# A change to a kernel

A Trainium2 kernel in raw Bass. Each change is traced through the code before it is run; then its result is given, and at the end why.

## The inputs

From the reference program:

~~~python
D_MODEL = 1024
BATCH = 1
SEQ = 512
DEPTH = 1
GRID_W = 64
NA_HEADS = 8
NA_HEAD_DIM = 64
NA_WIDTH = NA_HEADS * NA_HEAD_DIM
NA_WIN_ROWS = 8
NA_WIN_COLS = 16
DIFF_HEADS = 4
DIFF_HEAD_DIM = 64
DIFF_V_DIM = 2 * DIFF_HEAD_DIM
DIFF_QK = DIFF_HEADS * 2 * DIFF_HEAD_DIM
DIFF_WIDTH = DIFF_HEADS * DIFF_V_DIM
MIX_WIDTH = NA_WIDTH + DIFF_WIDTH
IN_WIDTH = 3 * NA_WIDTH + 2 * DIFF_QK + DIFF_WIDTH
IN_SPLITS = (NA_WIDTH, 2 * NA_WIDTH, 3 * NA_WIDTH, 3 * NA_WIDTH + DIFF_QK, 3 * NA_WIDTH + 2 * DIFF_QK)
ATTN_BLOCK = 128
T5_BUCKETS = 32
T5_MAX_DIST = 128
PEER_HEADS = 8
PEER_NKEYS = 128
PEER_N = PEER_NKEYS * PEER_NKEYS
PEER_DKEY = 256
PEER_TOPK = 16
PEER_CHUNK = 128
LN_EPS = 1e-5
DN_ALPHA = (2.0 * DEPTH) ** 0.25
DN_BETA = (8.0 * DEPTH) ** -0.25
NEG_BIG = -1e30
kernel_name = "hybrid_natten_diffattn_peer_encoder"
_drawn_inputs = setup_inputs
def setup_inputs(seed: int = 0) -> dict:
    key = jax.random.key(seed)
    ks = jax.random.split(key, 24)
    nrm = jax.random.normal
    f32 = jnp.float32
    d = D_MODEL
    return {
        "x": nrm(ks[0], (BATCH, SEQ, d), f32),
        "c": nrm(ks[1], (BATCH, d), f32),
        "w_ada": nrm(ks[2], (DEPTH, d, 6 * d), f32) * (0.2 * d ** -0.5),
        "b_ada": nrm(ks[3], (DEPTH, 6 * d), f32) * 0.01,
        "w_in": nrm(ks[4], (DEPTH, d, IN_WIDTH), f32) * d ** -0.5,
        "w_out": nrm(ks[5], (DEPTH, MIX_WIDTH, d), f32) * (MIX_WIDTH ** -0.5 * DN_BETA),
        "na_rpb": nrm(ks[6], (DEPTH, NA_HEADS, 2 * NA_WIN_ROWS - 1, 2 * NA_WIN_COLS - 1), f32) * 0.1,
        "t5_bias": nrm(ks[7], (T5_BUCKETS, DIFF_HEADS), f32) * 0.1,
        "lambda_q1": nrm(ks[8], (DEPTH, DIFF_HEAD_DIM), f32) * 0.1,
        "lambda_k1": nrm(ks[9], (DEPTH, DIFF_HEAD_DIM), f32) * 0.1,
        "lambda_q2": nrm(ks[10], (DEPTH, DIFF_HEAD_DIM), f32) * 0.1,
        "lambda_k2": nrm(ks[11], (DEPTH, DIFF_HEAD_DIM), f32) * 0.1,
        "diff_subln": 1.0 + 0.02 * nrm(ks[12], (DEPTH, DIFF_V_DIM), f32),
        "ln1_g": 1.0 + 0.02 * nrm(ks[13], (DEPTH, d), f32),
        "ln1_b": 0.02 * nrm(ks[14], (DEPTH, d), f32),
        "w_query": nrm(ks[15], (DEPTH, d, PEER_HEADS * PEER_DKEY), f32) * d ** -0.5,
        "sub_keys": nrm(ks[16], (DEPTH, 2, PEER_NKEYS, PEER_DKEY // 2), f32) * (PEER_DKEY // 2) ** -0.5,
        "expert_down": nrm(ks[17], (DEPTH, PEER_N, d), f32) * d ** -0.5,
        "expert_up": nrm(ks[18], (DEPTH, PEER_N, d), f32) * DN_BETA,
        "ln2_g": 1.0 + 0.02 * nrm(ks[19], (DEPTH, d), f32),
        "ln2_b": 0.02 * nrm(ks[20], (DEPTH, d), f32),
    }
def setup_inputs(seed=0):
    import zlib
    import numpy as np
    out = dict(_drawn_inputs(seed))
    spreads = {}
    factors = {'na_rpb': 2.71,
     'lambda_k1': 4.971,
     'lambda_q2': 5.427,
     'diff_subln': 2.797,
     'ln2_g': 2.835,
     'ln2_b': 2.949}
    for name, (base, spread) in spreads.items():
        noise = np.random.default_rng([zlib.crc32(name.encode()), seed]).standard_normal(out[name].shape)
        drawn = base * np.exp(spread * noise) if base else spread * noise
        out[name] = __import__('jax').numpy.asarray(drawn.astype(out[name].dtype))
    for name, factor in factors.items():
        out[name] = (out[name] * factor).astype(out[name].dtype)
    return out
~~~

## The kernel

This version passes the check below. Parts that the changes do not touch are left out, as marked.

~~~python
import math
from contextlib import ExitStack
import numpy as np
import concourse.bass as bass
from concourse import mybir
F32 = mybir.dt.float32
U32 = mybir.dt.uint32
ALU = mybir.AluOpType
ACT = mybir.ActivationFunctionType
AX_X = mybir.AxisListType.X
P = 128
D = 1024
SEQ = 512
TILES = SEQ // P
KB = D // P
HALF = 512
GRID_W = 64
GRID_H = SEQ // GRID_W
NA_HEADS, DH = 8, 64
WIN_ROWS, WIN_COLS = 8, 16
RPB_R, RPB_C = 2 * WIN_ROWS - 1, 2 * WIN_COLS - 1
DIFF_HEADS = 4
T5_BUCKETS, T5_MAX_DIST = 32, 128
PEER_HEADS, NKEYS, TOPK = 8, 128, 16
LN_EPS = 1e-5
ALPHA = 2.0 ** 0.25
LAMBDA_INIT = 0.8 - 0.6 * math.exp(-0.0)
NEG_BIG = -1e30
REMOVED = -3.4e38
T5_SPAN = SEQ + 3 * P
BANKS = 8
WSLOTS = 5
ADA_CHUNKS, IN_CHUNKS = 12, 6
ADA_FIRST = 4
STREAM = [("ada", i) for i in range(ADA_FIRST)]
# ... lines 36 to 38 left out
CHUNKS = len(STREAM)
ATT = [(t, h) for t in range(TILES) for h in range(NA_HEADS + DIFF_HEADS)]
NA_BIAS_SLOT = [0, 1]
T5_SLOT = 2
OUT_SLOT = [3, 4]
QUERY_SLOT = [0, 1, 2, 3]
DOWN_SLOTS, UP_SLOTS = 8, 16
HEADS = TILES * PEER_HEADS
LAG = 4
def maps_of(a):
    return 1 if ATT[a][1] < NA_HEADS else 2
# ... lines 50 to 72 left out
GROUPS = phase_a_groups()
INDEX = {g: i for i, g in enumerate(GROUPS)}
ON_DVE = ("ada", "scores", "values", "out")
def evacuated(g):
    on_dve = GROUPS[g][0] in ON_DVE
    return on_dve, sum((GROUPS[i][0] in ON_DVE) == on_dve for i in range(g + 1))
LAST_PROJ = INDEX[("proj", (STREAM.index(("proj", IN_CHUNKS - 1)), IN_CHUNKS - 1, 3))]
LAST_ADA = INDEX[("ada", (CHUNKS - 1, ADA_CHUNKS - 1, 0))]
EVAC = [evacuated(g) for g in range(len(GROUPS))]
MAPS_BEFORE = [sum(maps_of(b) for b in range(a)) for a in range(len(ATT) + 1)]
DIFFS_BEFORE = [sum(maps_of(b) == 2 for b in range(a)) for a in range(len(ATT) + 1)]
def build(nc, x, c, w_ada, b_ada, w_in, w_out, na_rpb, t5_bias, lambda_q1, lambda_k1, lambda_q2,
# ... lines 85 to 87 left out
    with ctx:
        def sb(name, shape, dt=F32):
            return ctx.enter_context(nc.sbuf_tensor(name, shape, dt))
        def sem(name):
            return ctx.enter_context(nc.semaphore(name))
        x_sb = sb("x_sb", [P, TILES, D])
# ... lines 94 to 96 left out
        key_scores = big[:, at:at + 8192].rearrange("p (h n) -> p h n", h=TILES * PEER_HEADS)
        ln_tmp = big[:, at:at + 2 * D].rearrange("p (a d) -> p a d", a=2)
        region_h = big[:, at + 2 * D:at + 2 * D + KB * SEQ]
        misc = big[:, at + 2 * D + KB * SEQ:at + 2 * D + KB * SEQ + 4096]
        region_qw = big[:, 0:region_q + region_w]
        region_v = sb("region_v", [P, TILES, D])
        mods = sb("mods", [P, 4, D])
        ident = sb("ident", [P, P])
        keys_t = sb("keys_t", [P, 2, NKEYS])
        subln = sb("subln", [P, P])
        expert_idx = sb("expert_idx", [P, TILES * PEER_HEADS * TOPK], U32)
        weights = sb("weights", [P, TILES * PEER_HEADS * TOPK])
        small = sb("small", [P, 64])
        stats = sb("stats", [P, 2, 6])
        h_t = region_h[:, :].rearrange("p (k s) -> p k s", k=KB)
        mixed = region_h[:, :].rearrange("p (t d) -> p t d", t=TILES)
        t5_stage = region_h[:, :].rearrange("p (h j) -> p h j", h=DIFF_HEADS)
        ln2_rows = mods[:, 1:3, :]
# ... lines 115 to 128 left out
        t5_bias_sb = w_flat[T5_SLOT][:, 0:DIFF_HEADS * T5_SPAN].rearrange("p (h j) -> p h j", h=DIFF_HEADS)
        downs = [region_qw[:, i * D:(i + 1) * D] for i in range(4)] + [w_flat[4][:, i * D:(i + 1) * D] for i in range(4)]
        ups = region_qw[:, region_q:region_q + UP_SLOTS * D].rearrange("p (r d) -> p r d", d=D)
        zeros = region_qw[:, 7168:7168 + HALF]
        diag = region_qw[:, 7680:8192].rearrange("p (r m) -> p r m", r=4)
        na_place_sb = mods[0:T5_BUCKETS, :, :].rearrange("p t d -> p (t d)")
        v_sb = region_v
        u_sb = region_v
# ... lines 137 to 145 left out
        best_v = misc[:, 2368:2384]
# ... lines 147 to 149 left out
        found = misc[:, 2656:2688].rearrange("p (a k) -> p a k", a=2)
        best_j = misc[:, 2688:2704].bitcast(U32)
        gate_exps = misc[:, 2816:2848].rearrange("p (r k) -> p r k", r=2)
        gate_arg = misc[:, 2848:2880].rearrange("p (r k) -> p r k", r=2)
        cand = misc[:, 2944:3200]
        match = misc[:, 3200:3712].rearrange("p (a k e) -> p a k e", a=2, k=TOPK)
        iota16 = sb("iota16", [P, TOPK])
        dots = misc[:, 3712:3744].rearrange("p (r k) -> p r k", r=2)
        acts = misc[:, 3744:3776].rearrange("p (r k) -> p r k", r=2)
        slot_w = misc[:, 3776:3808].rearrange("p (r k) -> p r k", r=2)
        gate_sum = misc[:, 3808:3810]
# ... lines 161 to 166 left out
        mean_var = small[:, 34:36]
        var4 = small[:, 36:40]
        rstd4 = small[:, 40:44]
        neg_half = small[:, 44:48]
        neg_lambda = small[:, 48:49]
        lam = small[:, 49:51]
        inv_o = small[:, 51:52]
        row_max = small[:, 52:58]
        lam_in = ln_tmp[:, 0, 0:4 * DH].rearrange("p (a d) -> p a d", a=4)
        bank = [ctx.enter_context(nc.psum_tensor(f"bank{i}", [P, HALF], F32)) for i in range(BANKS)]
        na_scr = nc.dram_tensor("na_scr", [GRID_W * NA_HEADS * RPB_R * GRID_W], F32, kind="Internal")
        t5_scr = nc.dram_tensor("t5_scr", [DIFF_HEADS * P * (D + 1)], F32, kind="Internal")
# ... lines 179 to 185 left out
        act_evac = sem("act_evac")
# ... lines 187 to 208 left out
        max_ready = sem("max_ready")
        ada_summed = sem("ada_summed")
        idx_ready = sem("idx_ready")
        gate_ready = sem("gate_ready")
        pool_paced = sem("pool_paced")
        dve_paced = sem("dve_paced")
        down_idx_copied = sem("down_idx_copied")
        up_idx_copied = sem("up_idx_copied")
        down_in = [sem(f"down_in{i}") for i in range(DOWN_SLOTS)]
        up_in = [sem(f"up_in{i}") for i in range(UP_SLOTS)]
        down_free = sem("down_free")
        up_free = sem("up_free")
        act_done = sem("act_done")
        weight_done = sem("weight_done")
        weight_copied = sem("weight_copied")
        diag_done = sem("diag_done")
        slot_summed = sem("slot_summed")
        zero_set = sem("zero_set")
        tile_summed = sem("tile_summed")
        sum_read = sem("sum_read")
        var2_ready = sem("var2_ready")
        sqrt_done = sem("sqrt_done")
        y_ready = sem("y_ready")
        stored = sem("stored")
# ... lines 233 to 237 left out
        def _(sp):
            sp.dma_start(x_sb[:, :, :], x[0].rearrange("(t p) d -> p t d", p=P)).then_inc(x_in, 16)
            sp.dma_start(c_col, c.rearrange("a (k p) -> p (a k)", p=P), allow_slow_non_contiguous=True).then_inc(tables_in, 16)
            sp.dma_start(na_place_sb, na_place).then_inc(tables_in, 16)
            sp.dma_start(t5_place_sb, t5_place).then_inc(tables_in, 16)
            sp.dma_start(t5_lhs, t5_bias).then_inc(tables_in, 16)
            sp.dma_start(keys_nat, sub_keys[0].rearrange("a n k -> n a k")).then_inc(tables_in, 16)
            sp.wait_ge(ones_set, 1)
            sp.dma_start(rpb_t[0:RPB_C, :], na_rpb[0].rearrange("h r c -> c (h r)"), allow_slow_non_contiguous=True).then_inc(rpb_in, 16)
            for i, v in enumerate((lambda_q1, lambda_k1, lambda_q2, lambda_k2)):
                sp.dma_start(lam_in[:, i, :], v[0].partition_broadcast(P)).then_inc(rows_in, 16)
# ... lines 249 to 251 left out
            def chunk_used(n):
                kind, i = STREAM[n]
                if kind == "ada":
                    sp.wait_ge(ada_summed, i + 1)
                else:
                    sp.wait_ge(pe_group, INDEX[("proj", (n, i, 3))] + 1)
            def load_chunk(n):
                kind, i = STREAM[n]
                src = (w_ada if kind == "ada" else w_in)[0, :, i * HALF:(i + 1) * HALF]
                if n >= WSLOTS:
                    chunk_used(n - WSLOTS)
                sp.dma_start(w_slot[n % WSLOTS], src.rearrange("(k p) n -> p k n", p=P))\
                  .then_inc(w_in_slot[n % WSLOTS], 16)
# ... lines 265 to 279 left out
            def load_na_bias(t):
                for half in range(2):
                    r = 2 * t + half
                    sp.dma_start(w_flat[NA_BIAS_SLOT[t % 2]][64 * half:64 * half + 64, :].rearrange("p (h s) -> p h s", h=NA_HEADS),
                                 bass.AP(na_scr, (WIN_ROWS - 1 - r) * GRID_W,
                                         [[NA_HEADS * RPB_R * GRID_W, GRID_W], [RPB_R * GRID_W, NA_HEADS],
                                          [1, SEQ]])).then_inc(na_bias_in[t % 2], 16)
# ... lines 287 to 323 left out
        def _(pool):
            steps = [0]
            def link(ins):
                steps[0] += 1
                ins.then_inc(pool_step, 1)
                pool.wait_ge(pool_step, steps[0])
            nc.gpsimd.memset(rpb_t, 1.0).then_inc(ones_set, 1)
            link(nc.gpsimd.memset(ident[:, :], 0.0))
            nc.gpsimd.affine_select(out=ident[:, :], in_=ident[:, :], compare_op=ALU.not_equal, fill=1.0,
                                    base=0, pattern=[[-1, P]], channel_multiplier=1).then_inc(consts, 1)
            nc.gpsimd.iota(iota16[:, :], [[1, TOPK]], base=0, channel_multiplier=0,
                           allow_small_or_imprecise_dtypes=True).then_inc(consts, 1)
            link(nc.gpsimd.memset(neg_half, -0.5))
            n = 0
            for width in [1] * TILES + [DIFF_HEADS] * TILES + [1] * (2 * TILES):
                pool.wait_ge(var_ready, n + 1)
                link(nc.gpsimd.tensor_scalar(var4[:, 0:width], var4[:, 0:width], LN_EPS, None, ALU.add))
                nc.gpsimd.tensor_tensor(rstd4[:, 0:width], var4[:, 0:width], neg_half[:, 0:width],
                                        ALU.pow).then_inc(rstd_ready, 1)
                n += 1
            def gather_downs(head, k):
                pool.wait_ge(idx_ready, head + 1)
                nc.gpsimd.tensor_copy(cur_idx[:, k, :], expert_idx[:, bass.ds(head * TOPK, TOPK)])\
                  .then_inc(down_idx_copied, 1)
                pool.wait_ge(down_idx_copied, head + 1)
                for j in range(TOPK):
                    if j % 4 == 0:
                        pool.wait_ge(down_free, head * TOPK + j + 4)
                        pool.sem_inc(pool_paced, 1)
                    nc.gpsimd.indirect_dma_start(
                        downs[j % DOWN_SLOTS], None, expert_down[0],
                        bass.IndirectOffsetOnAxis(cur_idx[:, k, j:j + 1], 0)).then_inc(down_in[j % DOWN_SLOTS], 16)
            def gather_ups(head, k):
                nc.gpsimd.tensor_copy(cur_idx[:, 2 + k, :], expert_idx[:, bass.ds(head * TOPK, TOPK)])\
                  .then_inc(up_idx_copied, 1)
                pool.wait_ge(up_idx_copied, head + 1)
                for j in range(TOPK):
                    if j % 4 == 0:
                        pool.wait_ge(up_free, head * TOPK + j + 4)
                        pool.sem_inc(pool_paced, 1)
                    nc.gpsimd.indirect_dma_start(
                        ups[:, j, :], None, expert_up[0],
                        bass.IndirectOffsetOnAxis(cur_idx[:, 2 + k, j:j + 1], 0)).then_inc(up_in[j], 16)
            with pool.Fori(0, LAG // 2) as pair:
                for k in range(2):
                    gather_downs(pair * 2 + k, k)
            with pool.Fori(0, (HEADS - LAG) // 2) as pair:
                for k in range(2):
                    gather_downs(pair * 2 + k + LAG, k)
                    gather_ups(pair * 2 + k, k)
            with pool.Fori((HEADS - LAG) // 2, HEADS // 2) as pair:
                for k in range(2):
                    gather_ups(pair * 2 + k, k)
        @block.tensor
        def _(pe):
            def product(ps, pairs):
                last = None
                for i, (a, b) in enumerate(pairs):
                    last = nc.tensor.matmul(ps, a, b, start=(i == 0), stop=(i == len(pairs) - 1))
                return last
# ... lines 384 to 386 left out
            for g, (kind, args) in enumerate(GROUPS):
# ... lines 388 to 461 left out
                elif kind == "u_t":
                    t, s = args
                    pe.wait_ge(u_ready, t + 1)
                    for i in range(4):
                        k = 4 * s + i
                        last = nc.tensor.transpose(ps[:, i * P:(i + 1) * P], u_sb[:, t, k * P:(k + 1) * P], ident[:, :])
                elif kind == "query":
                    t, b = args
                    slot = QUERY_SLOT[b]
                    if b == 0:
                        pe.wait_ge(act_evac, EVAC[INDEX[("u_t", (t, 1))]][1])
                    if t == 0:
                        pe.wait_ge(w_in_slot[slot], 16 * 5)
                    for i in range(4):
                        last = product(ps[:, i * P:(i + 1) * P],
                                       [(w_slot[slot][:, k, i * P:(i + 1) * P], u_t[:, k, :]) for k in range(KB)])
                elif kind == "key_scores":
                    t, b = args
                    pe.wait_ge(act_evac, EVAC[INDEX[("query", (t, b))]][1])
                    for i in range(4):
                        last = nc.tensor.matmul(ps[:, i * P:(i + 1) * P], query_t[:, 4 * b + i, :],
                                                keys_t[:, i % 2, :], start=True, stop=True)
                last.then_inc(pe_group, 1)
            pe.wait_ge(pe_group, len(GROUPS))
            pe.sem_inc(up_free, UP_SLOTS)
            pe.wait_ge(zero_set, 1)
            pe.wait_ge(act_evac, EVAC[-1][1])
            with pe.Fori(0, TILES) as t:
                pe.wait_ge(sum_read, t + 1)
                for s in range(2):
                    nc.tensor.matmul(bank[s][:, :], zeros[:, 0:P], zeros, start=True, stop=False)
                with pe.Fori(0, PEER_HEADS // 2) as pair:
                    for k in range(2):
                        for j in range(TOPK):
                            at = (t * (PEER_HEADS // 2) + pair) * 2 * TOPK + k * TOPK + j
                            pe.wait_ge(diag_done, at + 1)
                            pe.wait_ge(up_in[j], ((t * (PEER_HEADS // 2) + pair) * 2 + k + 1) * 16)
                            for s in range(2):
                                last = nc.tensor.matmul(bank[s][:, :], diag[:, j % 4, :],
# ... lines 501 to 503 left out
                for s in range(2):
                    last = nc.tensor.matmul(bank[s][:, :], zeros[:, 0:P], zeros, start=False, stop=True)
                last.then_inc(tile_summed, 1)
        @block.scalar
        def _(act):
            act.wait_ge(tables_in, 80)
            nc.scalar.activation(c_exp, c_col, ACT.Exp, scale=-1.0).then_inc(c_exp_done, 1)
            act.wait_ge(lam_sum, 2)
            nc.scalar.activation(lam, lam, ACT.Exp).then_inc(lam_exp, 1)
            for g, (kind, args) in enumerate(GROUPS):
                ps = bank[g % BANKS]
# ... lines 515 to 541 left out
                elif kind == "proj":
                    _, which, b = args
                    if (which, b) == (0, 0):
                        act.wait_ge(na_written, 16)
                    if which % 3 == 2:
                        dst = v_sb[:, b, (which // 3) * HALF:(which // 3 + 1) * HALF]
# ... lines 548 to 563 left out
                elif kind == "key_scores":
                    t, b = args
                    at = t * PEER_HEADS + 2 * b
                    if (t, b) == (0, 0):
                        act.wait_ge(u_ready, TILES)
                    dst = key_scores[:, at:at + 2, :].rearrange("p h n -> p (h n)")
                nc.scalar.activation(dst, ps if kind in ("keys_t", "na_table", "h_t") else ps[:, :], ACT.Copy, scale=scale).then_inc(act_evac, 1)
            def front(head, k):
                act.wait_ge(gate_ready, head + 1)
                nc.scalar.activation(gate_exps[:, k, :], gate_arg[:, k, :], ACT.Exp,
                                     accum_out=gate_sum[:, k:k + 1]).then_inc(act_done, 1)
                act.wait_ge(down_free, (head + 1) * TOPK + DOWN_SLOTS)
                nc.scalar.activation(acts[:, k, :], dots[:, k, :], ACT.Gelu).then_inc(act_done, 1)
            def diagonals(head, k):
                act.wait_ge(weight_done, head + 1)
                nc.scalar.activation(slot_w[:, k, :], weights[:, bass.ds(head * TOPK, TOPK)], ACT.Copy)\
                  .then_inc(weight_copied, 1)
                act.wait_ge(weight_copied, head + 1)
                for j in range(TOPK):
                    act.wait_ge(up_free, head * TOPK + j + UP_SLOTS - 4 + 1)
                    nc.scalar.activation(diag[:, j % 4, :], ident[:, :], ACT.Copy,
                                         scale=slot_w[:, k, j:j + 1]).then_inc(diag_done, 1)
            def finish_tile(t):
                act.wait_ge(var2_ready, t + 1)
                nc.scalar.activation(rstd4[:, 0:1], mean_var[:, 1:2], ACT.Sqrt, bias=var4[:, 0:1]).then_inc(sqrt_done, 1)
            with act.Fori(0, LAG // 2) as pair:
                for k in range(2):
                    front(pair * 2 + k, k)
            with act.Fori(0, TILES - 1) as t:
                with act.Fori(0, PEER_HEADS // 2) as pair:
                    for k in range(2):
                        head = t * PEER_HEADS + pair * 2 + k
                        front(head + LAG, k)
                        diagonals(head, k)
                finish_tile(t)
            with act.Fori((HEADS - PEER_HEADS) // 2, (HEADS - LAG) // 2) as pair:
                for k in range(2):
                    front(pair * 2 + k + LAG, k)
                    diagonals(pair * 2 + k, k)
            with act.Fori((HEADS - LAG) // 2, HEADS // 2) as pair:
                for k in range(2):
                    diagonals(pair * 2 + k, k)
            finish_tile(TILES - 1)
        @block.vector
        def _(dve):
            v = nc.vector
            steps = [0]
            norms = [0]
            def link(ins):
                steps[0] += 1
                ins.then_inc(dve_step, 1)
                dve.wait_ge(dve_step, steps[0])
            def statistics(src):
                for s in range(2):
                    last = v.bn_stats(stats[:, s, :], src[:, s * HALF:(s + 1) * HALF])
                link(last)
                link(v.bn_aggr(mean_var, stats[:, :, :]))
            def rsqrt_var(width):
                norms[0] += 1
                dve.wait_ge(rstd_ready, norms[0])
            def normalise(dst, src):
                statistics(src)
                v.tensor_copy(var4[:, 0:1], mean_var[:, 1:2]).then_inc(var_ready, 1)
                rsqrt_var(1)
                link(v.tensor_scalar(dst, src, mean_var[:, 0:1], rstd4[:, 0:1], ALU.subtract, ALU.mult))
            v.memset(ones, 1.0)
            dve.wait_ge(tables_in, 80)
            v.tensor_copy(t5_rep, t5_lhs.unsqueeze(2).to_broadcast([T5_BUCKETS, DIFF_HEADS, P])).then_inc(c_ready, 2)
            dve.wait_ge(c_exp_done, 1)
            link(v.tensor_scalar_add(c_exp, c_exp, 1.0))
# ... lines 634 to 750 left out
            def step(base, ins):
                local[0] += 1
                ins.then_inc(dve_step, 1)
                dve.wait_ge(dve_step, base + local[0])
            def step_alone(base, ins):
                step(base, ins)
                dve.sem_inc(dve_paced, 1)
            def choose_head(base, at):
                local[0] = 0
                step_alone(base, v.tensor_copy(head_scores, key_scores_of(at)))
                for a in range(2):
                    s = head_scores[:, a, :]
                    step_alone(base, v.max(top_v[:, a, 0:8], s))
                    step_alone(base, v.max_index(top_i[:, a, 0:8], top_v[:, a, 0:8], s))
                    step_alone(base, v.match_replace(s, top_v[:, a, 0:8], s, REMOVED))
                    step_alone(base, v.max(top_v[:, a, 8:16], s))
                    step_alone(base, v.max_index(top_i[:, a, 8:16], top_v[:, a, 8:16], s))
                step_alone(base, v.tensor_tensor(cand.rearrange("p (i j) -> p i j", i=TOPK),
                                           top_v[:, 0, :].unsqueeze(2).to_broadcast([P, TOPK, TOPK]),
                                           top_v[:, 1, :].unsqueeze(1).to_broadcast([P, TOPK, TOPK]), ALU.add))
                step_alone(base, v.max(best_v[:, 0:8], cand))
                step_alone(base, v.max_index(best_j[:, 0:8], best_v[:, 0:8], cand))
                step_alone(base, v.match_replace(cand, best_v[:, 0:8], cand, REMOVED))
                step_alone(base, v.max(best_v[:, 8:16], cand))
                step_alone(base, v.max_index(best_j[:, 8:16], best_v[:, 8:16], cand))
                v.tensor_scalar(best_ju[:, 0, :], best_j, 4, None, ALU.logical_shift_right)
                v.tensor_scalar(best_ju[:, 1, :], best_j, 15, None, ALU.bitwise_and)
                step(base, v.tensor_copy(top_if, top_i))
                step(base, v.tensor_copy(best_jf, best_ju))
                step(base, v.tensor_tensor(match.rearrange("p a k e -> p (a k) e"),
                                           best_jf.rearrange("p a k -> p (a k)").unsqueeze(2)
                                           .to_broadcast([P, 2 * TOPK, TOPK]),
                                           iota16[:, :].unsqueeze(1).to_broadcast([P, 2 * TOPK, TOPK]), ALU.is_equal))
                step(base, v.tensor_tensor(match, match, top_if.unsqueeze(2).to_broadcast([P, 2, TOPK, TOPK]), ALU.mult))
                step(base, v.tensor_reduce(found, match, AX_X, ALU.add))
                v.scalar_tensor_tensor(out=expert_idx[:, at * TOPK:(at + 1) * TOPK] if isinstance(at, int)
                                       else expert_idx[:, bass.ds(at * TOPK, TOPK)],
                                       in0=found[:, 0, :], scalar=float(NKEYS), in1=found[:, 1, :],
                                       op0=ALU.mult, op1=ALU.add).then_inc(idx_ready, 1)
            def key_scores_of(at):
                return key_scores[:, bass.ds(at, 1), :].rearrange("p h (a n) -> p (h a) n", a=2)
            def choose(head, k, base):
                choose_head(base, head)
                step(base, v.tensor_tensor(gate_arg[:, k, :], best_v, best_v[:, 0:1].to_broadcast([P, TOPK]),
                                           ALU.subtract))
                dve.sem_inc(gate_ready, 1)
                assert local[0] == CHOOSE_STEPS
            def dots_and_weights(pair, tile, base, choose_last=True):
                u_row = u_sb[:, tile, :] if isinstance(tile, int) else \
                    u_sb[:, bass.ds(tile, 1), :].rearrange("p a d -> p (a d)")
                v.tensor_copy(u_cur, u_row).then_inc(dve_step, 1)
                dve.wait_ge(dve_step, base + 1)
                dve.sem_inc(dve_paced, 1)
                base = base + 1
                for k in range(2):
                    head = pair * 2 + k
                    for j in range(TOPK):
                        slot = j % DOWN_SLOTS
                        dve.wait_ge(down_in[slot], (head * 2 + j // DOWN_SLOTS + 1) * 16)
                        v.tensor_tensor_reduce(out=downs[slot], in0=downs[slot], in1=u_cur, scale=1.0,
                                               scalar=0.0, op0=ALU.mult, op1=ALU.add,
                                               accum_out=dots[:, k, j:j + 1]).then_inc(down_free, 1)
                    if k == 0 or choose_last:
                        choose(head + 1, 1 - k, base)
                        base = base + CHOOSE_STEPS
                    dve.wait_ge(act_done, (head + 1) * 2)
                    local[0] = 0
                    step(base, v.reciprocal(gate_sum[:, k:k + 1], gate_sum[:, k:k + 1]))
                    base = base + 1
                    v.scalar_tensor_tensor(out=weights[:, head * TOPK:(head + 1) * TOPK] if isinstance(head, int)
                                           else weights[:, bass.ds(head * TOPK, TOPK)], in0=gate_exps[:, k, :],
                                           scalar=gate_sum[:, k:k + 1], in1=acts[:, k, :],
                                           op0=ALU.mult, op1=ALU.mult).then_inc(weight_done, 1)
            dve.wait_ge(consts, 2)
            dve.wait_ge(act_evac, EVAC[INDEX[("key_scores", (0, 0))]][1])
            v.memset(zeros, 0.0).then_inc(zero_set, 1)
            v.memset(var4[:, 0:1], LN_EPS)
            dve.sem_inc(sum_read, 1)
            dve.sem_inc(down_free, DOWN_SLOTS)
            first = steps[0]
            choose(0, 0, first)
            dve.wait_ge(act_evac, EVAC[INDEX[("key_scores", (0, 3))]][1])
            def finish_tile(t, base):
                local[0] = 0
                y = ln_tmp[:, 0, :]
                dve.wait_ge(tile_summed, t + 1)
                for s in range(2):
                    last = v.tensor_tensor(y[:, s * HALF:(s + 1) * HALF], bank[s][:, :],
                                           mods[:, 3, s * HALF:(s + 1) * HALF], ALU.mult)
                last.then_inc(sum_read, 1)
                dve.wait_ge(sum_read, t + 2)
                step(base, v.scalar_tensor_tensor(out=y, in0=x_sb[:, bass.ds(t, 1), :].rearrange("p a d -> p (a d)"),
                                                  scalar=ALPHA, in1=y, op0=ALU.mult, op1=ALU.add))
                for s in range(2):
                    last = v.bn_stats(stats[:, s, :], y[:, s * HALF:(s + 1) * HALF])
                step(base, last)
                dve.sem_inc(dve_paced, 1)
                v.bn_aggr(mean_var, stats[:, :, :]).then_inc(var2_ready, 1)
                dve.wait_ge(sqrt_done, t + 1)
                step(base, v.reciprocal(rstd4[:, 1:2], rstd4[:, 0:1]))
                step(base, v.tensor_scalar(y, y, mean_var[:, 0:1], rstd4[:, 1:2], ALU.subtract, ALU.mult))
                step(base, v.tensor_tensor(y, y, ln2_rows[:, 0, :], ALU.mult))
                assert local[0] == NORM_STEPS
                dve.wait_ge(y_free, t + 1)
                v.tensor_tensor(ln_tmp[:, 1, :], y, ln2_rows[:, 1, :], ALU.add).then_inc(y_ready, 1)
            first += CHOOSE_STEPS
            with dve.Fori(0, LAG // 2) as pair:
                dots_and_weights(pair, 0, first + pair * PAIR_STEPS)
            first += LAG // 2 * PAIR_STEPS
            dve.wait_ge(ln2_in, 32)
            dve.wait_ge(act_evac, EVAC[INDEX[("key_scores", (TILES - 1, 3))]][1])
            pairs = PEER_HEADS // 2
            with dve.Fori(0, TILES - 1) as t:
                base = first + t * TILE_STEPS
                with dve.Fori(0, (PEER_HEADS - LAG) // 2) as pair:
                    dots_and_weights(t * pairs + pair + LAG // 2, t, base + pair * PAIR_STEPS)
                base = base + (PEER_HEADS - LAG) // 2 * PAIR_STEPS
                with dve.Fori(0, LAG // 2) as pair:
                    dots_and_weights((t + 1) * pairs + pair, t + 1, base + pair * PAIR_STEPS)
                finish_tile(t, base + LAG // 2 * PAIR_STEPS)
            first += (TILES - 1) * TILE_STEPS
            with dve.Fori(0, (PEER_HEADS - LAG) // 2 - 1) as pair:
                dots_and_weights(pair + (TILES - 1) * pairs + LAG // 2, TILES - 1, first + pair * PAIR_STEPS)
            first += ((PEER_HEADS - LAG) // 2 - 1) * PAIR_STEPS
            dots_and_weights(HEADS // 2 - 1, TILES - 1, first, choose_last=False)
            finish_tile(TILES - 1, first + PAIR_STEPS - CHOOSE_STEPS)
CHOOSE_STEPS, NORM_STEPS = 23, 5
PAIR_STEPS = 1 + 2 * (CHOOSE_STEPS + 1)
TILE_STEPS = PEER_HEADS // 2 * PAIR_STEPS + NORM_STEPS
def finish_maps(v, dve, link, a, row_inv, row_sum, exp_done, neg_lambda, probs, diff_done):
    lo = (a % 3) * 2
    n = maps_of(a)
    dve.wait_ge(exp_done, MAPS_BEFORE[a + 1])
    link(v.reciprocal(row_inv[:, lo:lo + n], row_sum[:, lo:lo + n]))
    if n == 2:
        link(v.tensor_tensor(row_inv[:, lo + 1:lo + 2], row_inv[:, lo + 1:lo + 2], neg_lambda, ALU.mult))
        link(v.tensor_scalar(probs[:, a % 3, 1, :], probs[:, a % 3, 1, :], row_inv[:, lo + 1:lo + 2], None, ALU.mult))
        v.scalar_tensor_tensor(out=probs[:, a % 3, 0, :], in0=probs[:, a % 3, 0, :], scalar=row_inv[:, lo:lo + 1],
                               in1=probs[:, a % 3, 1, :], op0=ALU.mult, op1=ALU.add).then_inc(diff_done, 1)
def na_placement():
    col = np.arange(GRID_W)
    start = np.clip(col - WIN_COLS // 2, 0, GRID_W - WIN_COLS)
    valid = (col[None] >= start[:, None]) & (col[None] < start[:, None] + WIN_COLS)
    off = np.clip(col[None] - col[:, None], -(WIN_COLS - 1), WIN_COLS - 1) + WIN_COLS - 1
    place = np.zeros((T5_BUCKETS, GRID_W, GRID_W), np.float32)
    for o in range(RPB_C):
        place[o] = (off == o) & valid
    place[RPB_C] = np.where(valid, 0.0, NEG_BIG)
    return place.reshape(T5_BUCKETS, GRID_W * GRID_W)
def t5_placement():
    rel = np.arange(D) - (SEQ - 1)
    half = T5_BUCKETS // 2
    exact = half // 2
    n = np.abs(rel)
    far = np.maximum(n, 1).astype(np.float32)
    large = exact + (np.log(far / np.float32(exact)) / np.float32(math.log(T5_MAX_DIST / exact))
                     * np.float32(half - exact)).astype(np.int32)
    bucket = np.where(rel > 0, half, 0) + np.where(n < exact, n, np.minimum(large, half - 1))
    return (bucket[None] == np.arange(T5_BUCKETS)[:, None]).astype(np.float32)
_INS = ["x", "c", "w_ada", "b_ada", "w_in", "w_out", "na_rpb", "t5_bias", "lambda_q1", "lambda_k1",
        "lambda_q2", "lambda_k2", "diff_subln", "ln1_g", "ln1_b", "w_query", "sub_keys", "expert_down",
        "expert_up", "ln2_g", "ln2_b"]
def kernel(**inputs):
# ... lines 914 to 920 left out
    for name, a in given.items():
        arrays[f"in_{name}"] = a
        args.append(nc.dram_tensor(f"in_{name}", a.shape, mybir.dt.from_np(a.dtype), kind="ExternalInput").ap())
    args.append(nc.dram_tensor("out_x", (1, SEQ, D), F32, kind="ExternalOutput").ap())
# ... lines 925 to 928 left out
~~~

## The check

Each version is built for the chip and then run in the instruction-level simulator with its race detector on. The run must end, and the outputs must be finite and agree with the reference within bounds. A version can fail by a data race, a semaphore race, a deadlock, NaN or inf, wrong values, a read of memory that it has not written, or a refusal by the build. The simulator fills memory that was never written with NaN and refuses most reads of bytes that still belong to an earlier tile.

## Change 1, to the kernel above

~~~diff
--- before.py
+++ after.py
@@ -105,7 +105,6 @@
         keys_t = sb("keys_t", [P, 2, NKEYS])
         subln = sb("subln", [P, P])
         expert_idx = sb("expert_idx", [P, TILES * PEER_HEADS * TOPK], U32)
-        weights = sb("weights", [P, TILES * PEER_HEADS * TOPK])
         small = sb("small", [P, 64])
         stats = sb("stats", [P, 2, 6])
         h_t = region_h[:, :].rearrange("p (k s) -> p k s", k=KB)
@@ -129,8 +128,10 @@
         t5_bias_sb = w_flat[T5_SLOT][:, 0:DIFF_HEADS * T5_SPAN].rearrange("p (h j) -> p h j", h=DIFF_HEADS)
         downs = [region_qw[:, i * D:(i + 1) * D] for i in range(4)] + [w_flat[4][:, i * D:(i + 1) * D] for i in range(4)]
         ups = region_qw[:, region_q:region_q + UP_SLOTS * D].rearrange("p (r d) -> p r d", d=D)
-        zeros = region_qw[:, 7168:7168 + HALF]
-        diag = region_qw[:, 7680:8192].rearrange("p (r m) -> p r m", r=4)
+        zeros = region_qw[:, 4096:4096 + HALF]
+        diag = region_qw[:, 4608:5120].rearrange("p (r m) -> p r m", r=4)
+        gate_arg = region_qw[:, 7168:7680]
+        weights = dots_all = region_qw[:, 7680:8192]
         na_place_sb = mods[0:T5_BUCKETS, :, :].rearrange("p t d -> p (t d)")
         v_sb = region_v
         u_sb = region_v
@@ -150,7 +151,6 @@
         found = misc[:, 2656:2688].rearrange("p (a k) -> p a k", a=2)
         best_j = misc[:, 2688:2704].bitcast(U32)
         gate_exps = misc[:, 2816:2848].rearrange("p (r k) -> p r k", r=2)
-        gate_arg = misc[:, 2848:2880].rearrange("p (r k) -> p r k", r=2)
         cand = misc[:, 2944:3200]
         match = misc[:, 3200:3712].rearrange("p (a k e) -> p a k e", a=2, k=TOPK)
         iota16 = sb("iota16", [P, TOPK])
@@ -172,6 +172,7 @@
         lam = small[:, 49:51]
         inv_o = small[:, 51:52]
         row_max = small[:, 52:58]
+        sums = ln_tmp[:, 0, :]
         lam_in = ln_tmp[:, 0, 0:4 * DH].rearrange("p (a d) -> p a d", a=4)
         bank = [ctx.enter_context(nc.psum_tensor(f"bank{i}", [P, HALF], F32)) for i in range(BANKS)]
         na_scr = nc.dram_tensor("na_scr", [GRID_W * NA_HEADS * RPB_R * GRID_W], F32, kind="Internal")
@@ -209,15 +210,16 @@
         max_ready = sem("max_ready")
         ada_summed = sem("ada_summed")
         idx_ready = sem("idx_ready")
-        gate_ready = sem("gate_ready")
         pool_paced = sem("pool_paced")
         dve_paced = sem("dve_paced")
+        act_paced = sem("act_paced")
         down_idx_copied = sem("down_idx_copied")
         up_idx_copied = sem("up_idx_copied")
         down_in = [sem(f"down_in{i}") for i in range(DOWN_SLOTS)]
         up_in = [sem(f"up_in{i}") for i in range(UP_SLOTS)]
         down_free = sem("down_free")
         up_free = sem("up_free")
+        dots_done = sem("dots_done")
         act_done = sem("act_done")
         weight_done = sem("weight_done")
         weight_copied = sem("weight_copied")
@@ -226,6 +228,7 @@
         zero_set = sem("zero_set")
         tile_summed = sem("tile_summed")
         sum_read = sem("sum_read")
+        sums_free = sem("sums_free")
         var2_ready = sem("var2_ready")
         sqrt_done = sem("sqrt_done")
         y_ready = sem("y_ready")
@@ -485,9 +488,8 @@
             pe.wait_ge(pe_group, len(GROUPS))
             pe.sem_inc(up_free, UP_SLOTS)
             pe.wait_ge(zero_set, 1)
-            pe.wait_ge(act_evac, EVAC[-1][1])
             with pe.Fori(0, TILES) as t:
-                pe.wait_ge(sum_read, t + 1)
+                pe.wait_ge(sum_read, t * 2 + 2)
                 for s in range(2):
                     nc.tensor.matmul(bank[s][:, :], zeros[:, 0:P], zeros, start=True, stop=False)
                 with pe.Fori(0, PEER_HEADS // 2) as pair:
@@ -569,13 +571,15 @@
                     dst = key_scores[:, at:at + 2, :].rearrange("p h n -> p (h n)")
                 nc.scalar.activation(dst, ps if kind in ("keys_t", "na_table", "h_t") else ps[:, :], ACT.Copy, scale=scale).then_inc(act_evac, 1)
             def front(head, k):
-                act.wait_ge(gate_ready, head + 1)
-                nc.scalar.activation(gate_exps[:, k, :], gate_arg[:, k, :], ACT.Exp,
+                act.wait_ge(dots_done, head + 1)
+                act.sem_inc(act_paced, 1)
+                nc.scalar.activation(gate_exps[:, k, :], gate_arg[:, bass.ds(head * TOPK, TOPK)], ACT.Exp,
                                      accum_out=gate_sum[:, k:k + 1]).then_inc(act_done, 1)
-                act.wait_ge(down_free, (head + 1) * TOPK + DOWN_SLOTS)
-                nc.scalar.activation(acts[:, k, :], dots[:, k, :], ACT.Gelu).then_inc(act_done, 1)
+                nc.scalar.activation(acts[:, k, :], dots_all[:, bass.ds(head * TOPK, TOPK)], ACT.Gelu)\
+                  .then_inc(act_done, 1)
             def diagonals(head, k):
                 act.wait_ge(weight_done, head + 1)
+                act.sem_inc(act_paced, 1)
                 nc.scalar.activation(slot_w[:, k, :], weights[:, bass.ds(head * TOPK, TOPK)], ACT.Copy)\
                   .then_inc(weight_copied, 1)
                 act.wait_ge(weight_copied, head + 1)
@@ -583,27 +587,33 @@
                     act.wait_ge(up_free, head * TOPK + j + UP_SLOTS - 4 + 1)
                     nc.scalar.activation(diag[:, j % 4, :], ident[:, :], ACT.Copy,
                                          scale=slot_w[:, k, j:j + 1]).then_inc(diag_done, 1)
-            def finish_tile(t):
+            def take_sums(t):
+                act.wait_ge(sums_free, t + 1)
+                act.wait_ge(tile_summed, t + 1)
+                for s in range(2):
+                    nc.scalar.activation(sums[:, s * HALF:(s + 1) * HALF], bank[s][:, :], ACT.Copy).then_inc(sum_read, 1)
+            def deviation(t):
                 act.wait_ge(var2_ready, t + 1)
                 nc.scalar.activation(rstd4[:, 0:1], mean_var[:, 1:2], ACT.Sqrt, bias=var4[:, 0:1]).then_inc(sqrt_done, 1)
-            with act.Fori(0, LAG // 2) as pair:
+            def weigh(pair):
                 for k in range(2):
                     front(pair * 2 + k, k)
+                    diagonals(pair * 2 + k, k)
+            nc.scalar.activation(zeros.rearrange("p (a m) -> p a m", a=4), ident[:, :].unsqueeze(1)
+                                 .to_broadcast([P, 4, P]), ACT.Copy, scale=0.0).then_inc(zero_set, 1)
+            act.sem_inc(sum_read, 2)
+            pairs = PEER_HEADS // 2
+            weigh(0)
             with act.Fori(0, TILES - 1) as t:
-                with act.Fori(0, PEER_HEADS // 2) as pair:
-                    for k in range(2):
-                        head = t * PEER_HEADS + pair * 2 + k
-                        front(head + LAG, k)
-                        diagonals(head, k)
-                finish_tile(t)
-            with act.Fori((HEADS - PEER_HEADS) // 2, (HEADS - LAG) // 2) as pair:
-                for k in range(2):
-                    front(pair * 2 + k + LAG, k)
-                    diagonals(pair * 2 + k, k)
-            with act.Fori((HEADS - LAG) // 2, HEADS // 2) as pair:
-                for k in range(2):
-                    diagonals(pair * 2 + k, k)
-            finish_tile(TILES - 1)
+                with act.Fori(1, pairs) as pair:
+                    weigh(t * pairs + pair)
+                take_sums(t)
+                weigh(t * pairs + pairs)
+                deviation(t)
+            with act.Fori((TILES - 1) * pairs + 1, TILES * pairs) as pair:
+                weigh(pair)
+            take_sums(TILES - 1)
+            deviation(TILES - 1)
         @block.vector
         def _(dve):
             v = nc.vector
@@ -789,13 +799,21 @@
                                        op0=ALU.mult, op1=ALU.add).then_inc(idx_ready, 1)
             def key_scores_of(at):
                 return key_scores[:, bass.ds(at, 1), :].rearrange("p h (a n) -> p (h a) n", a=2)
-            def choose(head, k, base):
+            def choose(head, base):
                 choose_head(base, head)
-                step(base, v.tensor_tensor(gate_arg[:, k, :], best_v, best_v[:, 0:1].to_broadcast([P, TOPK]),
+                step(base, v.tensor_tensor(at_head(gate_arg, head), best_v, best_v[:, 0:1].to_broadcast([P, TOPK]),
                                            ALU.subtract))
-                dve.sem_inc(gate_ready, 1)
                 assert local[0] == CHOOSE_STEPS
-            def dots_and_weights(pair, tile, base, choose_last=True):
+            def at_head(a, head):
+                return a[:, head * TOPK:(head + 1) * TOPK] if isinstance(head, int) else a[:, bass.ds(head * TOPK, TOPK)]
+            def weigh(head, k, base):
+                dve.wait_ge(act_done, (head + 1) * 2)
+                local[0] = 0
+                step(base, v.reciprocal(gate_sum[:, k:k + 1], gate_sum[:, k:k + 1]))
+                v.scalar_tensor_tensor(out=at_head(weights, head), in0=gate_exps[:, k, :],
+                                       scalar=gate_sum[:, k:k + 1], in1=acts[:, k, :],
+                                       op0=ALU.mult, op1=ALU.mult).then_inc(weight_done, 1)
+            def heads(pair, tile, base, weighs=True, choose_last=True):
                 u_row = u_sb[:, tile, :] if isinstance(tile, int) else \
                     u_sb[:, bass.ds(tile, 1), :].rearrange("p a d -> p (a d)")
                 v.tensor_copy(u_cur, u_row).then_inc(dve_step, 1)
@@ -810,73 +828,77 @@
                         v.tensor_tensor_reduce(out=downs[slot], in0=downs[slot], in1=u_cur, scale=1.0,
                                                scalar=0.0, op0=ALU.mult, op1=ALU.add,
                                                accum_out=dots[:, k, j:j + 1]).then_inc(down_free, 1)
+                    dve.wait_ge(down_free, (head + 1) * TOPK + DOWN_SLOTS)
+                    v.tensor_copy(at_head(dots_all, head), dots[:, k, :]).then_inc(dots_done, 1)
+                    if weighs:
+                        weigh(head - LAG, k, base)
+                        base = base + 1
                     if k == 0 or choose_last:
-                        choose(head + 1, 1 - k, base)
+                        choose(head + 1, base)
                         base = base + CHOOSE_STEPS
-                    dve.wait_ge(act_done, (head + 1) * 2)
-                    local[0] = 0
-                    step(base, v.reciprocal(gate_sum[:, k:k + 1], gate_sum[:, k:k + 1]))
-                    base = base + 1
-                    v.scalar_tensor_tensor(out=weights[:, head * TOPK:(head + 1) * TOPK] if isinstance(head, int)
-                                           else weights[:, bass.ds(head * TOPK, TOPK)], in0=gate_exps[:, k, :],
-                                           scalar=gate_sum[:, k:k + 1], in1=acts[:, k, :],
-                                           op0=ALU.mult, op1=ALU.mult).then_inc(weight_done, 1)
             dve.wait_ge(consts, 2)
             dve.wait_ge(act_evac, EVAC[INDEX[("key_scores", (0, 0))]][1])
-            v.memset(zeros, 0.0).then_inc(zero_set, 1)
             v.memset(var4[:, 0:1], LN_EPS)
-            dve.sem_inc(sum_read, 1)
             dve.sem_inc(down_free, DOWN_SLOTS)
             first = steps[0]
-            choose(0, 0, first)
+            choose(0, first)
             dve.wait_ge(act_evac, EVAC[INDEX[("key_scores", (0, 3))]][1])
-            def finish_tile(t, base):
+            def residual(t, base):
                 local[0] = 0
-                y = ln_tmp[:, 0, :]
-                dve.wait_ge(tile_summed, t + 1)
+                dve.wait_ge(sum_read, t * 2 + 4)
+                step(base, v.tensor_tensor(sums, sums, mods[:, 3, :], ALU.mult))
+                step(base, v.scalar_tensor_tensor(out=sums, in0=x_sb[:, t, :] if isinstance(t, int) else
+                                                  x_sb[:, bass.ds(t, 1), :].rearrange("p a d -> p (a d)"),
+                                                  scalar=ALPHA, in1=sums, op0=ALU.mult, op1=ALU.add))
                 for s in range(2):
-                    last = v.tensor_tensor(y[:, s * HALF:(s + 1) * HALF], bank[s][:, :],
-                                           mods[:, 3, s * HALF:(s + 1) * HALF], ALU.mult)
-                last.then_inc(sum_read, 1)
-                dve.wait_ge(sum_read, t + 2)
-                step(base, v.scalar_tensor_tensor(out=y, in0=x_sb[:, bass.ds(t, 1), :].rearrange("p a d -> p (a d)"),
-                                                  scalar=ALPHA, in1=y, op0=ALU.mult, op1=ALU.add))
-                for s in range(2):
-                    last = v.bn_stats(stats[:, s, :], y[:, s * HALF:(s + 1) * HALF])
+                    last = v.bn_stats(stats[:, s, :], sums[:, s * HALF:(s + 1) * HALF])
                 step(base, last)
                 dve.sem_inc(dve_paced, 1)
                 v.bn_aggr(mean_var, stats[:, :, :]).then_inc(var2_ready, 1)
+                assert local[0] == RESIDUAL_STEPS
+            def finish(t, base):
+                local[0] = 0
                 dve.wait_ge(sqrt_done, t + 1)
                 step(base, v.reciprocal(rstd4[:, 1:2], rstd4[:, 0:1]))
-                step(base, v.tensor_scalar(y, y, mean_var[:, 0:1], rstd4[:, 1:2], ALU.subtract, ALU.mult))
-                step(base, v.tensor_tensor(y, y, ln2_rows[:, 0, :], ALU.mult))
+                step(base, v.tensor_scalar(sums, sums, mean_var[:, 0:1], rstd4[:, 1:2], ALU.subtract, ALU.mult))
+                step(base, v.tensor_tensor(sums, sums, ln2_rows[:, 0, :], ALU.mult))
                 assert local[0] == NORM_STEPS
                 dve.wait_ge(y_free, t + 1)
-                v.tensor_tensor(ln_tmp[:, 1, :], y, ln2_rows[:, 1, :], ALU.add).then_inc(y_ready, 1)
+                v.tensor_tensor(ln_tmp[:, 1, :], sums, ln2_rows[:, 1, :], ALU.add).then_inc(y_ready, 1)
+                dve.wait_ge(y_ready, t + 1)
+                dve.sem_inc(sums_free, 1)
+            def round_of(t, base, last):
+                pairs = PEER_HEADS // 2
+                with dve.Fori(0, pairs - 1) as pair:
+                    heads((t + 1) * pairs + pair, t + 1, base + pair * PAIR_STEPS)
+                base = base + (pairs - 1) * PAIR_STEPS
+                residual(t, base)
+                base = base + RESIDUAL_STEPS
+                heads((t + 1) * pairs + pairs - 1, t + 1, base, choose_last=not last)
+                finish(t, base + PAIR_STEPS - (CHOOSE_STEPS if last else 0))
             first += CHOOSE_STEPS
             with dve.Fori(0, LAG // 2) as pair:
-                dots_and_weights(pair, 0, first + pair * PAIR_STEPS)
-            first += LAG // 2 * PAIR_STEPS
+                heads(pair, 0, first + pair * (PAIR_STEPS - 2), weighs=False)
+            first += LAG // 2 * (PAIR_STEPS - 2)
+            dve.wait_ge(act_evac, EVAC[INDEX[("key_scores", (TILES - 1, 3))]][1])
+            with dve.Fori(0, (PEER_HEADS - LAG) // 2) as pair:
+                heads(pair + LAG // 2, 0, first + pair * PAIR_STEPS)
+            first += (PEER_HEADS - LAG) // 2 * PAIR_STEPS
+            dve.sem_inc(sums_free, 1)
             dve.wait_ge(ln2_in, 32)
-            dve.wait_ge(act_evac, EVAC[INDEX[("key_scores", (TILES - 1, 3))]][1])
-            pairs = PEER_HEADS // 2
-            with dve.Fori(0, TILES - 1) as t:
-                base = first + t * TILE_STEPS
-                with dve.Fori(0, (PEER_HEADS - LAG) // 2) as pair:
-                    dots_and_weights(t * pairs + pair + LAG // 2, t, base + pair * PAIR_STEPS)
-                base = base + (PEER_HEADS - LAG) // 2 * PAIR_STEPS
-                with dve.Fori(0, LAG // 2) as pair:
-                    dots_and_weights((t + 1) * pairs + pair, t + 1, base + pair * PAIR_STEPS)
-                finish_tile(t, base + LAG // 2 * PAIR_STEPS)
-            first += (TILES - 1) * TILE_STEPS
-            with dve.Fori(0, (PEER_HEADS - LAG) // 2 - 1) as pair:
-                dots_and_weights(pair + (TILES - 1) * pairs + LAG // 2, TILES - 1, first + pair * PAIR_STEPS)
-            first += ((PEER_HEADS - LAG) // 2 - 1) * PAIR_STEPS
-            dots_and_weights(HEADS // 2 - 1, TILES - 1, first, choose_last=False)
-            finish_tile(TILES - 1, first + PAIR_STEPS - CHOOSE_STEPS)
-CHOOSE_STEPS, NORM_STEPS = 23, 5
+            with dve.Fori(0, TILES - 2) as t:
+                round_of(t, first + t * ROUND_STEPS, False)
+            first += (TILES - 2) * ROUND_STEPS
+            round_of(TILES - 2, first, True)
+            first += ROUND_STEPS - CHOOSE_STEPS
+            with dve.Fori(0, LAG // 2) as pair:
+                for k in range(2):
+                    weigh(pair * 2 + k + HEADS - LAG, k, first + pair * 2 + k)
+            residual(TILES - 1, first + LAG)
+            finish(TILES - 1, first + LAG + RESIDUAL_STEPS)
+CHOOSE_STEPS, RESIDUAL_STEPS, NORM_STEPS = 23, 3, 3
 PAIR_STEPS = 1 + 2 * (CHOOSE_STEPS + 1)
-TILE_STEPS = PEER_HEADS // 2 * PAIR_STEPS + NORM_STEPS
+ROUND_STEPS = PEER_HEADS // 2 * PAIR_STEPS + RESIDUAL_STEPS + NORM_STEPS
 def finish_maps(v, dve, link, a, row_inv, row_sum, exp_done, neg_lambda, probs, diff_done):
     lo = (a % 3) * 2
     n = maps_of(a)
~~~

### Trace

1. The diff in order.
 - `weights` loses its own SBUF tensor. `zeros` and `diag` move to `region_qw` columns 4096:4608 and 4608:5120. `gate_arg` becomes 7168:7680; `weights = dots_all` is 7680:8192. `sums` names `ln_tmp[:, 0, :]`.
 - Semaphores: `gate_ready` goes; `act_paced`, `dots_done`, `sums_free` come.
 - PE drops its `act_evac` wait and waits `sum_read >= 2t+2`.
 - ACT: `front` and `diagonals` now run per head without lag; ACT fills `zeros`, copies banks 0 and 1 to `sums`, and takes the square root in `deviation`.
 - DVE: weighing lags the dots by 4 heads; `finish_tile` splits into `residual` and `finish`, with new step constants.

2. Placement. The old code wrote 7168:7680 from DVE after `key_scores (0, 0)`; `gate_arg` head 0 is first written at that same point. The first write of `dots_all` comes after `key_scores (0, 3)`, where the old `diag` there was written by ACT after all evacuations. Does anything of tiles 1 to 3 still live at 7680:8192 or 4096:5120? The definitions of `u_t`, `query_t`, `u_cur` and `cur_idx` are in lines left out, so this is not settled. For 4096:5120, if phase-A operands lie there, ACT writes only after its last evacuation, which needs the last PE group. PE matmuls complete in program order by the Trainium skill's TensorE page, so those reads are over. No printed line shows a conflict.

3. `zeros` on ACT: input `ident[:, :].unsqueeze(1).to_broadcast([P, 4, P])`, output [128, 4, 128], Copy, `scale=0.0`. Both are SBUF and dim 0 steps one row. `ident` holds 0 and 1, so the result is 0. Is `ident` ordered for ACT? PE transposes with it before the evacuations ACT has waited for; the wait on `consts` in PE is in left-out lines, but those transposes need it. `zero_set` fires on the activation's completion.

4. Removed PE wait. The first `start=True` matmuls overwrite banks 0 and 1. However, `act.sem_inc(sum_read, 2)` is a sequencer step and does not prove ACT's last evacuations complete. However `pe.wait_ge(zero_set, 1)` stands before it, and `zero_set` belongs to an ACT instruction later than every evacuation; the Trainium skill's PSUM page gives ScalarE a strict FIFO queue. The evacuations precede `zeros` in it, so the wait is covered.

5. Head 0 by hand. DVE: `choose(0)` writes `gate_arg` 0:16 and waits. The 16 dots raise `down_free` to 8+16=24; the new wait is `(0+1)*16+8=24`, exact. The copy into `dots_all` raises `dots_done` to 1. ACT `front(0)` waits 1, then Exp and Gelu give `act_done` 2. `diagonals(0)` waits `weight_done` 1, which DVE gives only inside head 4.

6. Is that lag a deadlock? Pool issues downs 0..3, then downs 4, ups 0, downs 5, ups 1. Ups 1 waits `up_free` 20, thus PE work on head 0, thus `weigh(0)`, which follows dots of head 4, whose gathers are already issued. Middle: ups n needs head n-1, weighed after dots n+3; downs n+3 precede ups n-1 in the queue. `idx_ready` for head n+4 comes from `choose` right after `weigh(n-1)`. No cycle.

7. Reuse of `gate_exps`, `acts`, `gate_sum` at slot k: `front(head+2)` follows `diagonals(head)`, which waited for `weight_done`, whose instruction read them. `weights` overwriting `dots_all[head]` follows `act_done >= 2(head+1)`, so Gelu has read it. `diag` slot j%4 still waits `up_free >= head*16+j+13`: at j=4 one matmul pair of that head is done. All closed.

8. Tile boundary, t=0. Before the rounds DVE has done heads 0..7, weighed 0..3, and raised `sums_free` to 1. In the round, heads 8..13 weigh 4..9. `weigh(8)` needs `front(8)`, which follows ACT `take_sums(0)`: it waits `sums_free` 1 and `tile_summed` 1. The tile needs heads up to 7, weighed at head 11. Two copies raise `sum_read` from 2 to 4. PE tile 1 waits 4, so nothing touches the banks together. DVE `residual(0)` waits 4.
 ACT then weighs heads 8 and 9 (needs `weigh(9)` at head 13, before the residual) and waits `var2_ready` 1. DVE goes to heads 14 and 15; `weigh(10)` needs `front(10)`, after `deviation(0)`, whose condition is already given. No cycle.

9. Last tile. Round t=2 does heads 24..31, weighing 20..27, and finishing brings `sums_free` to 4. The tail weighs 28..31. ACT: pair 12 by `weigh(2*4+4)`, then pairs 13..15, then `take_sums(3)` with `sums_free` 4 and `deviation(3)`. `sum_read` ends at 2+8=10, the value `residual(3)` awaits. Counts agree.

10. Step arithmetic. `choose`: 1+10+1+5+5+1=23. A pair: 1+2*(1+23)=49=`PAIR_STEPS`; without weighing 47. `residual`: mult, add, statistics = 3. `finish` = 3. Round = 4*49+6, as `ROUND_STEPS`. The last round omits one choose, 23, subtracted in both places. The tail's four single steps equal LAG, so `first + LAG` holds.

11. `sums` over `key_scores`: both start at `at`, so `sums` covers heads 0..3 and row 1 covers 4..7. Does ACT overwrite scores unread? `sums_free` is raised after heads 0..7 with `choose` through head 8, and `choose_head` waits for its copy out of `key_scores`. Later tiles: `finish` waits `y_ready` before `sums_free`, so the last reader of `sums` is complete despite a sequencer increment.

12. Small operands. `mean_var` written at `residual` is read by ACT after `var2_ready` and by DVE after `sqrt_done`; the pair between touches neither `stats` nor `rstd4`. `var4` epsilon is set by DVE before any `var2_ready`. `ln2_in` is awaited before the rounds, before `ln2_rows` is read. `key_scores (3, 3)` is awaited before `choose` of head 8.

13. Weighing. The riskiest access is ACT writing `sums` over `key_scores` and over the previous tile's row; `act.wait_ge(sums_free, t + 1)` closes it. Next is the PE start without `act_evac`, closed by `zero_set`. The remaining doubt is what left-out lines place in 4096:5120 and 7680:8192. The forecast is a pass.

Verdict before the run: it passes the check (chance of passing: 83 in 100).

### Result

The version passed the check.

## Why change 1 passed

A near version failed with a data race:

~~~text
PsumBankConflict: PSUM bank conflict (core 0): PE WRITE(bank1) and the earlier Activation READ(bank1) both use PSUM bank 1, partitions 0-31, and nothing orders them: the earlier instruction is Activation instruction #366 and engine PE is only synchronized with Activation instructions through #365.
Prior Instruction I-3648 : ACT Activation out=[dt.float32@big_set+29184:[[38912, 128], [1, 512]]] in=[dt.float32@bank1_set:[[512, 128], [1, 512]], 0, 1, 0] func=ActivationFunctionType.Copy  update:S[sum_read]++1
[cut]
~~~

From that version to this one:

~~~diff
--- before.py
+++ after.py
@@ -213,4 +213,5 @@
         pool_paced = sem("pool_paced")
         dve_paced = sem("dve_paced")
+        act_paced = sem("act_paced")
         down_idx_copied = sem("down_idx_copied")
         up_idx_copied = sem("up_idx_copied")
@@ -572,4 +573,5 @@
             def front(head, k):
                 act.wait_ge(dots_done, head + 1)
+                act.sem_inc(act_paced, 1)
                 nc.scalar.activation(gate_exps[:, k, :], gate_arg[:, bass.ds(head * TOPK, TOPK)], ACT.Exp,
                                      accum_out=gate_sum[:, k:k + 1]).then_inc(act_done, 1)
@@ -578,4 +580,5 @@
             def diagonals(head, k):
                 act.wait_ge(weight_done, head + 1)
+                act.sem_inc(act_paced, 1)
                 nc.scalar.activation(slot_w[:, k, :], weights[:, bass.ds(head * TOPK, TOPK)], ACT.Copy)\
                   .then_inc(weight_copied, 1)
@@ -837,5 +840,4 @@
             dve.wait_ge(act_evac, EVAC[INDEX[("key_scores", (0, 0))]][1])
             v.memset(var4[:, 0:1], LN_EPS)
-            dve.sem_inc(sum_read, 1)
             dve.sem_inc(down_free, DOWN_SLOTS)
             first = steps[0]
~~~

The easiest place to break is the reuse of banks 0 and 1 at a tile boundary. `take_sums` raises `sum_read` once per bank copy, and PE restarts both banks after `pe.wait_ge(sum_read, t * 2 + 2)`. The code decides it: a wait on a counted semaphore proves both copies only if the starting value is exactly 2, from `act.sem_inc(sum_read, 2)`. Then tile 1 waits for 4, which needs 2+2.

The near version kept `dve.sem_inc(sum_read, 1)` from the old scheme, so the count began at 3. The bank 0 copy alone made 4, and PE wrote bank 1 while its copy was unordered. The message names that pair: the bank 1 read with `update:S[sum_read]++1` is Activation #366, and PE is synchronized only through #365, which matches the bank 0 copy. In the same version `residual(0)`, waiting for 4, could also pass before the second half of `sums` was written (not run to that report).

In the older kernel that increment was right: DVE raised `sum_read` once per tile and PE waited `t + 1`. On the chip the Trainium skill's PSUM page says such an overlap raises `PSUM_COLLISION` and corrupts reads; the near version was not run there.

The trace in hindsight. The forecast was right. Step 8 decided it: "Two copies raise `sum_read` from 2 to 4. PE tile 1 waits 4"; step 9 repeats the count to 2+8=10, which equals 3*2+4. Neither step names the removed DVE increment, but the start of 2 depends on its removal. Step 2 left open what unseen lines place in columns 4096:5120 and 7680:8192; the pass settles that for the simulator only. Step 3 on `ident`, and the `up_free` increments in steps 6 and 7, rested on lines left out.

To carry over. When a change moves the producer of a counted semaphore to another engine or alters its increments per round, add up every initial increment on all engines and check that each round's wait cannot be met before the last increment that the access behind it depends on.
